# A change to a kernel

A Trainium2 kernel in raw Bass. Each change is traced through the code before it is run; then its result is given, and at the end why.

## The inputs

From the reference program:

~~~python
D_MODEL = 1024
BATCH = 1
SEQ = 128
DEPTH = 2
DEC_BATCH = 1
DEC_SEQ = 512
PAST_LEN = 256
GRID_W = 64
MIX_WIDTH = D_MODEL
ATT_WIDTH = MIX_WIDTH // 2
CONV_WIDTH = MIX_WIDTH - ATT_WIDTH
N_ATT_HEADS = 4
V_HEAD_DIM = ATT_WIDTH // N_ATT_HEADS
QK_HEAD_DIM = V_HEAD_DIM // 2
N_CONV_GROUPS = 8
CONV_K = 3
ROPE_BASE = 10000.0
D_FF = 2816
N_EXPERTS = 8
TOP_K = 2
D_FF_EXPERT = 1408
N_DENSE = (DEPTH + 1) // 2
N_MOE = DEPTH // 2
N_MOD = 6
Q_BLOCK = 128
NORM_EPS = 1e-6
IN_COLS = 3 * ATT_WIDTH + 3 * CONV_WIDTH
kernel_name = 'hybrid_diffattn_shortconv_prefix_dit_step'
_drawn_inputs = setup_inputs
def setup_inputs(seed: int = 0) -> dict:
    key = jax.random.key(seed)
    ks = jax.random.split(key, 21)
    f32 = jnp.float32
    def nrm(k, shape, s):
        return jax.random.normal(k, shape, f32) * s
    return {
        'x_prompt': nrm(ks[0], (BATCH, SEQ, D_MODEL), 1.0),
        'x_sample': nrm(ks[1], (DEC_BATCH, DEC_SEQ, D_MODEL), 1.0),
        'cache_k': nrm(ks[2], (DEC_BATCH, DEPTH, PAST_LEN, N_ATT_HEADS, 2, QK_HEAD_DIM), 1.0),
        'cache_v': nrm(ks[3], (DEC_BATCH, DEPTH, PAST_LEN, N_ATT_HEADS, V_HEAD_DIM), 1.0),
        'c': nrm(ks[4], (DEC_BATCH, D_MODEL), 1.0),
        'c_ctx': nrm(ks[5], (D_MODEL,), 1.0),
        'w_ada': nrm(ks[6], (DEPTH, D_MODEL, N_MOD * D_MODEL), 0.5 * D_MODEL ** -0.5),
        'b_ada': nrm(ks[7], (DEPTH, N_MOD * D_MODEL), 0.01),
        'norm_mix_g': 1.0 + nrm(ks[8], (DEPTH, D_MODEL), 0.02),
        'norm_ffn_g': 1.0 + nrm(ks[9], (DEPTH, D_MODEL), 0.02),
        'w_in': nrm(ks[10], (DEPTH, D_MODEL, IN_COLS), D_MODEL ** -0.5),
        'lambda_qk': nrm(ks[11], (DEPTH, 4, QK_HEAD_DIM), 0.1),
        'subln_g': 1.0 + nrm(ks[12], (DEPTH, V_HEAD_DIM), 0.02),
        'conv_w': nrm(ks[13], (DEPTH, CONV_K, CONV_WIDTH), CONV_K ** -0.5),
        'w_out': nrm(ks[14], (DEPTH, MIX_WIDTH, D_MODEL), MIX_WIDTH ** -0.5),
        'w_gu_dense': nrm(ks[15], (N_DENSE, D_MODEL, 2 * D_FF), D_MODEL ** -0.5),
        'w_down_dense': nrm(ks[16], (N_DENSE, D_FF, D_MODEL), D_FF ** -0.5),
        'w_router': nrm(ks[17], (N_MOE, D_MODEL, N_EXPERTS), D_MODEL ** -0.5),
        'w_gu_moe': nrm(ks[18], (N_MOE, N_EXPERTS, D_MODEL, 2 * D_FF_EXPERT), D_MODEL ** -0.5),
        'w_down_moe': nrm(ks[19], (N_MOE, N_EXPERTS, D_FF_EXPERT, D_MODEL), D_FF_EXPERT ** -0.5),
        'final_g': 1.0 + nrm(ks[20], (D_MODEL,), 0.02),
    }
def setup_inputs(seed=0):
    import zlib
    import numpy as np
    out = dict(_drawn_inputs(seed))
    spreads = {}
    factors = {'norm_mix_g': 2.804,
     'norm_ffn_g': 3.576,
     'subln_g': 24.885,
     'final_g': 8.812,
     'cache_k': 8.0,
     'cache_v': 8.0}
    for name, (base, spread) in spreads.items():
        noise = np.random.default_rng([zlib.crc32(name.encode()), seed]).standard_normal(out[name].shape)
        drawn = base * np.exp(spread * noise) if base else spread * noise
        out[name] = __import__('jax').numpy.asarray(drawn.astype(out[name].dtype))
    for name, factor in factors.items():
        out[name] = (out[name] * factor).astype(out[name].dtype)
    return out
~~~

## The kernel

This version passes the check below. Parts that the changes do not touch are left out, as marked.

~~~python
from contextlib import ExitStack
import concourse.bass as bass
from concourse import mybir
P = 128
D = 1024
KB = D // P
CTX, LAT, PAST = 128, 512, 256
T = CTX + LAT
HALF = T // 2
TT = T // P
NKEY = LAT + PAST
KCOLS = T + PAST
KT = KCOLS // P
LAYERS = 2
HEADS, QK, VH = 4, 64, 128
CONV_BLOCKS = 4
EXPERTS = 8
CAP = 256
ROUNDS = -(-T // CAP)
ST = CAP // P
FF = 1408
FB = FF // P
EPS = 1e-6
CHUNK = 8 * P
RAW, SPLIT = 6, 3
ADA_CH, IN_CH, OUT_CH, UNIT_CH = 48, 24, 8, 33
LAM_INIT = [0.8 - 0.6 * 2.718281828459045 ** (-0.3 * l) for l in range(LAYERS)]
SWAP = [(i + 16) % 32 for i in range(32)]
# ... lines 29 to 32 left out
ALU = mybir.AluOpType
ACT = mybir.ActivationFunctionType
AX = mybir.AxisListType.X
SEGMENTS = [(0, slice(0, CTX), slice(0, CTX), 0), (0, slice(CTX, HALF), slice(CTX, HALF), 1),
            (1, slice(0, HALF), slice(HALF, T), 1)]
TOKENS_OF = [(slice(0, CTX), 0), (slice(CTX, T), 1)]
def unit_groups():
    groups = []
    for c in range(2 * FB):
        groups.append((c, c, True, True, [(i, i) for i in range(KB)]))
    pieces = [(d, k) for d in range(KB) for k in range(FB)]
    for c in range(FB):
        part = [(i, *pieces[8 * c + i]) for i in range(8)]
        for d in sorted({p[1] for p in part}):
            mine = [(i, k) for i, dd, k in part if dd == d]
            groups.append((2 * FB + c, 2 * FB + d, mine[0][0] == 0, mine[-1][1] == FB - 1, mine))
    return groups
UNIT = unit_groups()
EXPERT = [("gather", i, i, None) for i in range(2)] + [("turn", i, 2 + i, None) for i in range(ST)] \
    + [("scatter", d, 4 + d, None) for d in range(KB)] + [("gu", c, 12 + c, c) for c in range(2 * FB)] \
    + [("down", k, 34, 2 * FB + k) for k in range(FB)]
EXPERT_BLOCKS = 36
EXPERT_OPERANDS = 2 + FB + ST
ADA_FIRST = [("rows", 0, k, k) for k in range(KB)] + [("rows", 1, 0, KB), ("turn", 0, 0, None)] \
    + [("rows", 1, k, KB + k) for k in range(1, KB - 1)] + [("norm", 0, 0, None)] \
    + [("rows", 1, KB - 1, 2 * KB - 1), ("spread", 0, 0, None), ("turn", 1, 0, None)]
ADA_BLOCK = {("rows", 0): 0, ("rows", 1): 1, ("turn", 0): 2, ("turn", 1): 3, ("norm", 0): 4, ("spread", 0): 4}
# ... lines 60 to 74 left out
DENSE = mingle([("unit", u, i) for u in range(2) for i in range(len(UNIT))], range(5, 9),
               lambda i: i > 0 and i % len(UNIT) < 2 * FB)
IN_KINDS = [("k", j) for j in range(4)] + [("q", j) for j in range(4)] + [("v", j) for j in range(4)] \
    + [("gc", j) for j in range(4)] + [("xin", j) for j in range(4)] + [("gb", j) for j in range(4)]
IN_SEQ = {l: [] for l in range(LAYERS)}
# ... lines 80 to 86 left out
def numbered(seq):
    out, c = [], 0
    for item in seq:
        has = item[1] == "rows" if item[0] == "ada" else item[0] == "unit" and UNIT[item[2]][2] \
            or item[0] not in ("turn", "unit")
        out.append((item, c if has else None))
        c += has
    return out, c
def blocks_of(seq):
    at, count, out = {}, 0, []
    for item in seq:
        key = item if item[0] == "ada" else (item[1], UNIT[item[2]][1])
        if key not in at:
            at[key] = count
            count += 1
        out.append(at[key])
    return out, count
IN_ITEMS = {l: numbered(IN_SEQ[l]) for l in range(LAYERS)}
DENSE_ITEMS = numbered(DENSE)
DENSE_BLOCKS = blocks_of(DENSE)
def plan():
    at, n, q, g = {}, 0, 0, 0
    for l in range(LAYERS):
# ... lines 110 to 115 left out
        else:
            steps += [("route", 0, 3 + TT, 3 + TT),
                      ("ffn", ROUNDS * EXPERTS * UNIT_CH, ROUNDS * EXPERTS * len(EXPERT),
                       ROUNDS * EXPERTS * EXPERT_BLOCKS),
                      ("last", 0, KB, KB)]
        for name, dn, dq, dg in steps:
            at[l, name] = (n, q, g)
            n, q, g = n + dn, q + dq, g + dg
    at["final"] = (n, q, g)
    return at
AT = plan()
NORM_AT = [(0, ADA_FIRST.index(("norm", 0, 0, None)), ADA_BLOCK["norm", 0]), AT[0, "norm2"], AT[1, "norm1"],
           AT[1, "norm2"], AT["final"]]
SPREAD_AT = [ADA_FIRST.index(("spread", 0, 0, None))] + [_at[1] + 1 for _at in NORM_AT[1:]]
STEPS = [(h, t, 0, CTX) if t == 0 else (h, t, CTX, NKEY) for h in range(HEADS) for t in range(TT)]
NS = len(STEPS)
def hybrid_step(nc, xT, condT, ada_w, in_w, out_w, gu_w, down_w, router_w, b_ada, g_mix, g_ffn, g_fin, lam_qk,
                subln, conv_w, kcT, vc, cos, sin, ident, iota, below, moe_down_w, y, newk, newv):
    with ExitStack() as ctx:
        def sb(name, shape, dt=F32, c=ctx):
            return c.enter_context(nc.sbuf_tensor(name, shape, dt))
        def sem(name):
            return ctx.enter_context(nc.semaphore(name))
        x = sb("x", [P, KB, T])
        a_hi = sb("a_hi", [P, KB, T], F32R)
        a_lo = sb("a_lo", [P, KB, T], F32R)
        raw = sb("raw", [P, RAW, CHUNK])
        w_hi = sb("w_hi", [P, SPLIT, CHUNK], F32R)
        w_lo = sb("w_lo", [P, SPLIT, CHUNK], F32R)
        st = sb("st", [P, 2, T])
        tt = sb("tt", [P, 2, T])
        sq = sb("sq", [P, 2, T])
# ... lines 148 to 153 left out
        ones = sb("ones", [P, P])
        idn = sb("idn", [P, P])
        cond = sb("cond", [P, KB, 2])
        cs = sb("cs", [P, KB, 2])
# ... lines 158 to 163 left out
        gfin = sb("gfin", [P, KB])
        lq = sb("lq", [P, LAYERS, 4 * QK])
        lp = sb("lp", [P, 2 * QK])
        lsum = sb("lsum", [P, 2])
        lexp = sb("lexp", [P, 2])
# ... lines 169 to 189 left out
        before = sb("before", [P, TT + 1, EXPERTS])
# ... lines 191 to 198 left out
            kT = sb("kT", [P, HEADS, KCOLS], c=mix)
            qT = sb("qT", [P, HEADS, T], c=mix)
# ... lines 201 to 203 left out
            pT = sb("pT", [P, 2, NKEY], c=mix)
            with ExitStack() as vs:
                vT = sb("vT", [P, HEADS, T], c=vs)
            pr = sb("pr", [P, 2, 2, NKEY], c=mix)
# ... lines 208 to 225 left out
        ps = ctx.enter_context(nc.psum_tensor("ps", [P, 4, 2, 512], F32))
        S = ps[:, 0:3].rearrange("p a b c -> p a (b c)")
        PT = ps[:, 3].rearrange("p b c -> p (b c)")[:, 0:NKEY]
        OT = ps[:, 3, 1, NKEY - 512:512].rearrange("p (a b) -> p a b", a=2)
# ... lines 230 to 253 left out
        ahi_done = sem("ahi_done")
        alo_done = sem("alo_done")
        kq_raw = sem("kq_raw")
        kq_ready = sem("kq_ready")
        vt_ready = sem("vt_ready")
        gcx_ready = sem("gcx_ready")
        conv_ready = sem("conv_ready")
        vtok_ready = sem("vtok_ready")
        row_done = sem("row_done")
        lam_sum = sem("lam_sum")
        lam_exp = sem("lam_exp")
        scores_done = sem("scores_done")
        max_done = sem("max_done")
        exp_done = sem("exp_done")
        comb_done = sem("comb_done")
        tr_done = sem("tr_done")
        pt_ready = sem("pt_ready")
        pv_done = sem("pv_done")
        att_ready = sem("att_ready")
        att_sq = sem("att_sq")
        att_root = sem("att_root")
        att_norm = sem("att_norm")
        silu_done = sem("silu_done")
        t_done = sem("t_done")
        dv_ready = sem("dv_ready")
        ev_ready = sem("ev_ready")
        lgT_ready = sem("lgT_ready")
        mask_ready = sem("mask_ready")
        most_ready = sem("most_ready")
        gates_set = sem("gates_set")
        gates_hi = sem("gates_hi")
        gates_ready = sem("gates_ready")
# ... lines 286 to 307 left out
        def _(sp):
            def load(n, src, it=0, per=0):
                if n >= RAW:
                    sp.wait_ge(lo_done, n - RAW + 1 + per * it)
                sp.dma_start(raw[:, n % RAW, :], src).then_inc(raw_full[n % RAW], 16)
            def load_cache(l):
                sp.dma_start(kT[:, :, T:KCOLS], kcT[l]).then_inc(cache_in[l], 16)
                sp.dma_start(vtok[:, TT:KT, :], vc[l]).then_inc(cache_in[l], 16)
            sp.dma_start(cond[:], condT).then_inc(cond_in, 16)
# ... lines 317 to 328 left out
            for l in range(LAYERS):
                w = 0
                for item, c in IN_ITEMS[l][0]:
                    if c == RAW:
# ... lines 333 to 335 left out
                        else:
                            sp.wait_ge(pv_done, l * NS)
                            sp.wait_ge(mm_done, AT[l, "norm1"][1])
                        load_cache(l)
# ... lines 340 to 348 left out
                sp.wait_ge(kq_raw, 8 * l + 4)
                sp.dma_start(newk[l], kT[:, :, 0:CTX]).then_inc(k_out, 16)
                sp.wait_ge(vt_ready, 4 * (l + 1))
                sp.dma_start(newv[l], vT[:, :, 0:CTX]).then_inc(v_out, 16)
# ... lines 353 to 363 left out
                    def experts(first):
                        with sp.Fori(0, EXPERTS // 2) as it:
                            for c in range(2, 2 * UNIT_CH + 2):
                                u, cc = c // UNIT_CH, c % UNIT_CH
                                e = 2 * it + u
                                src = gu_w[2 * FB * (2 + e) + cc] if cc < 2 * FB else moe_down_w[e, cc - 2 * FB]
                                load(n + c, src, first + it, 2 * UNIT_CH)
# ... lines 371 to 384 left out
        def _(pe):
            def open_block(g, it=0, per=0):
                if g >= 4:
                    pe.wait_ge(blk_free, g - 3 + per * it)
            def product(out, wsl, opnd_hi, opnd_lo, first, last):
                s, i = wsl
                whi = w_hi[:, s, i * P:(i + 1) * P]
                wlo = w_lo[:, s, i * P:(i + 1) * P]
                for w, o, f, e in ((whi, opnd_hi, first, False), (whi, opnd_lo, False, False),
                                   (wlo, opnd_hi, False, last)):
                    for hf in range(2):
                        ins = nc.tensor.matmul(out[:, hf, 0:HALF], w, o[:, hf * HALF:(hf + 1) * HALF],
                                               start=f, stop=e)
                return ins
            def project_out(l, opnd):
                n0, q0, g0 = AT[l, "out"]
                order = [4, 5, 6, 7, 0, 1, 2, 3]
                two_blocks([(n0, g0), (n0 + 1, g0 + 1)], opnd, order, HEADS, KB)
                for c in range(2, OUT_CH):
                    pe.wait_ge(lo_done, n0 + c + 1)
                    open_block(g0 + c)
                    for j, k in enumerate(order):
                        ins = product(ps[:, (g0 + c) % 4], ((n0 + c) % SPLIT, k), a_hi[:, k, :], a_lo[:, k, :],
                                      j == 0, j == KB - 1)
                    ins.then_inc(mm_done, 1)
            def sums_of(g, col, parts):
                for t in range(TT):
                    for squares in parts:
                        ins = nc.tensor.matmul(ps[:, g % 4, 0, col + t:col + t + 1], squares[:, t * P:(t + 1) * P],
                                               ones[:, 0:1], start=squares is parts[0], stop=squares is parts[-1])
                ins.then_inc(mm_done, 1)
            def spread(g, d):
                for hf in range(2):
                    ins = nc.tensor.matmul(ps[:, g % 4, hf, 0:HALF], ones[:], d[:, hf * HALF:(hf + 1) * HALF],
                                           start=True, stop=True)
                ins.then_inc(mm_done, 1)
            def norm_sums(i):
                n0, q0, g0 = NORM_AT[i]
                open_block(g0)
                pe.wait_ge(ss_add, KB * (i + 1))
                sums_of(g0, 0, [ss[:], sq[:, (KB - 1) % 2, :]])
            def norm_spread(i):
                pe.wait_ge(diag_ready, i + 1)
                spread(NORM_AT[i][2], diag[:].rearrange("p t c -> p (t c)"))
            def weigh_conditions(n, g, first, last):
                pe.wait_ge(lo_done, n + 1)
                k = first[1]
                for w in (w_hi, w_lo):
                    for hf in range(2):
                        ins = nc.tensor.matmul(ps[:, g % 4, hf, :], cs4[:, k, :],
                                               w[:, n % SPLIT, hf * 512:(hf + 1) * 512],
                                               start=(first[0] and w is w_hi), stop=(last and w is w_lo))
                ins.then_inc(mm_done, 1)
            def turn_rows(g, count):
                pe.wait_ge(row_done, count)
                open_block(g)
                for j in range(KB):
                    ins = nc.tensor.transpose(ps[:, g % 4, 0, 4 * j:4 * j + 4], mrow[0:4, j * P:(j + 1) * P],
                                              idn[0:4, 0:4])
                ins.then_inc(mm_done, 1)
            def two_blocks(blocks, opnd, order, j0=0, j1=KB):
                if j0 == 0:
                    for n, g in blocks:
                        pe.wait_ge(lo_done, n + 1)
                        open_block(g)
                for j in range(j0, j1):
                    k = order[j]
                    pe.wait_ge(alo_done, opnd + j + 1)
                    for n, g in blocks:
                        ins = product(ps[:, g % 4], (n % SPLIT, k), a_hi[:, k, :], a_lo[:, k, :], j == 0, j == KB - 1)
                        if j == KB - 1:
                            ins.then_inc(mm_done, 1)
            pe.wait_ge(ones_set, 1)
            for l in range(LAYERS):
# ... lines 459 to 477 left out
                for b, (item, c) in enumerate(IN_ITEMS[l][0]):
                    if b < 2:
                        continue
                    kind, j = item[0], item[1]
                    if kind == "ada":
                        if c is None:
                            turn_rows(g0 + b, item[2] + 1)
                        else:
                            open_block(g0 + b)
                            weigh_conditions(n0 + c, g0 + b, (True, item[3]), True)
                        continue
                    if kind != "turn":
                        pe.wait_ge(lo_done, n0 + c + 1)
                    open_block(g0 + b)
                    if kind == "turn":
                        pe.wait_ge(vt_ready, 4 * l + j + 1)
                        for t in range(TT):
                            ins = nc.tensor.transpose(ps[:, (g0 + b) % 4, t // 4, (t % 4) * P:(t % 4 + 1) * P],
                                                      vT[:, j, t * P:(t + 1) * P], idn[:])
                    else:
                        for k in range(KB):
                            ins = product(ps[:, (g0 + b) % 4], ((n0 + c) % SPLIT, k), a_hi[:, k, :], a_lo[:, k, :],
                                          k == 0, k == KB - 1)
                    ins.then_inc(mm_done, 1)
                if l == 0:
                    pe.wait_ge(late_in, 16 * 10)
                pe.wait_ge(blk_free, g0 + len(IN_SEQ[l]))
                pe.wait_ge(kq_ready, 8 * (l + 1))
                pe.wait_ge(cache_in[l], 32)
                pe.wait_ge(vtok_ready, 4 * (l + 1))
                def scores(m):
                    if m >= 2 * NS:
                        return
                    h, t, k0, nk = STEPS[m // 2]
                    s = m % 2
                    if m >= 3:
                        pe.wait_ge(exp_done, 2 * l * NS + m - 2)
                    for c0 in range(0, nk, 512):
                        c1 = min(nk, c0 + 512)
                        ins = nc.tensor.matmul(S[:, m % 3, c0:c1], qT[QK * s:QK * (s + 1), h, t * P:(t + 1) * P],
                                               kT[QK * s:QK * (s + 1), h, k0 + c0:k0 + c1],
                                               start=True, stop=True)
                    ins.then_inc(scores_done, 1)
                def weigh_values(i):
                    h, t, k0, nk = STEPS[i]
                    pe.wait_ge(pt_ready, l * NS + i + 1)
                    for j in range(nk // P):
                        ins = nc.tensor.matmul(OT[:, i % 2, :], vtok[:, k0 // P + j, h * VH:(h + 1) * VH],
                                               pT[:, i % 2, j * P:(j + 1) * P], start=(j == 0), stop=(j == nk // P - 1))
                    ins.then_inc(pv_done, 1)
                for m in range(3):
                    scores(m)
                for i, (h, t, k0, nk) in enumerate(STEPS):
                    scores(2 * i + 3)
                    if i > 0:
                        weigh_values(i - 1)
                    scores(2 * i + 4)
                    pe.wait_ge(comb_done, l * NS + i + 1)
                    if i > 0:
                        pe.wait_ge(att_ready, l * NS + i)
                    for j in range(nk // P):
                        ins = nc.tensor.transpose(PT[:, j * P:(j + 1) * P], pr[:, i % 2, 0, j * P:(j + 1) * P], idn[:])
                    ins.then_inc(tr_done, 1)
                weigh_values(NS - 1)
                n0, q0, g0 = AT[l, "sub"]
                pe.wait_ge(att_ready, (l + 1) * NS)
                pe.wait_ge(pt_ready, (l + 1) * NS)
                pe.wait_ge(exp_done, 2 * (l + 1) * NS)
                on0, oq0, og0 = AT[l, "out"]
                first = [(on0, og0), (on0 + 1, og0 + 1)]
                order = [4, 5, 6, 7, 0, 1, 2, 3]
                for h in range(HEADS):
                    pe.wait_ge(att_sq, HEADS * l + h + 1)
                    sums_of(g0, TT * h, [sq[:, h % 2, :]])
                    if h % 2:
                        two_blocks(first, operand[l, "cat"], order, h - 1, h + 1)
                for h in range(HEADS):
                    pe.wait_ge(att_diag, HEADS * l + h + 1)
# ... lines 556 to 562 left out
                if l % 2 == 0:
                    two_blocks([(n0, g0), (n0 + 1, g0 + 1)], operand[l, "h2"], list(range(KB)))
                    for i, (item, c) in enumerate(DENSE_ITEMS[0]):
                        if i < 2:
                            continue
                        g = g0 + DENSE_BLOCKS[0][i]
                        if item[0] == "ada":
                            if c is None:
                                turn_rows(g, item[2] + 1)
                            else:
                                open_block(g)
                                weigh_conditions(n0 + c, g, (True, item[3]), True)
                            continue
                        u = item[1]
                        uc, b, new_chunk, end, pieces = UNIT[item[2]]
# ... lines 578 to 619 left out
                    def scatter(g, d, u, j=0, per=None):
                        for st_ in range(ST):
                            for part in (ey_hi, ey_lo):
                                for hf in range(2):
                                    ins = nc.tensor.matmul(ps[:, g % 4, hf, 0:HALF], part[:, st_, d * P:(d + 1) * P],
                                                           selT[:, u, st_, hf * HALF:(hf + 1) * HALF],
                                                           start=(st_ == 0 and part is ey_hi),
                                                           stop=(st_ == ST - 1 and part is ey_lo))
                        ins.then_inc(mm_done, 1)
# ... lines 629 to 686 left out
                    def experts(first):
                        with pe.Fori(0, EXPERTS // 2) as it:
                            for u in range(2):
                                expert(u, it, first + it)
# ... lines 691 to 708 left out
        def _(act):
            def split_hi(n, q, it=0, pern=0, perq=0):
                s = n % SPLIT
                act.wait_ge(raw_full[n % RAW], 16 * (n // RAW + 1) + 16 * (pern // RAW) * it)
                if q > 0:
                    act.wait_ge(mm_done, q + perq * it)
                nc.scalar.activation(w_hi[:, s, :], raw[:, n % RAW, :], ACT.Copy).then_inc(hi_done, 1)
            def square(i, kb, dst_sem=sq_done):
                m = KB * i + kb
                if i == 0:
                    act.wait_ge(x_in[kb], 16)
                else:
                    act.wait_ge(x_new, KB * (i - 1) + kb + 1)
                if m >= 2:
                    act.wait_ge(ss_add, m - 1)
                nc.scalar.activation(sq[:, m % 2, :], x[:, kb, :], ACT.Square).then_inc(dst_sem, 1)
            def root(i, width):
                n0, q0, g0 = NORM_AT[i]
                act.wait_ge(mm_done, q0 + 1)
                nc.scalar.activation(rms[:, 0, :], ps[:, g0 % 4, 0, 0:TT], ACT.Sqrt,
                                     bias=eps[:, 0:1], scale=1.0 / width).then_inc(root_done, 1)
            def modulate(i, opnd):
                l, which = i // 2, i % 2
                act.wait_ge(mod_ready, 2 * l + which + 1)
                for kb in range(KB):
# ... lines 734 to 744 left out
                    act.wait_ge(h_done, KB * i + kb + 1)
                    nc.scalar.activation(a_hi[:, kb, :], tt[:, kb % 2, :], ACT.Copy).then_inc(ahi_done, 1)
            def take_rows(grp, g0):
                nc.scalar.activation(mrow[0:4, :].rearrange("p (a b) -> p a b", a=2),
                                     ps[0:4, (g0 + ADA_BLOCK["rows", grp]) % 4, :, :], ACT.Copy).then_inc(row_done, 1)
            split_hi(0, 0)
            split_hi(1, 0)
            act.wait_ge(cond_in, 16)
            nc.scalar.activation(cs[:], cond[:], ACT.Silu).then_inc(silu_c, 1)
            act.wait_ge(silu_c, 1)
            nc.scalar.activation(cs4[:, :, 0:2], cs[:], ACT.Copy).then_inc(cs_hi, 1)
            for l in range(LAYERS):
                if l == 0:
# ... lines 758 to 775 left out
                for b, (item, c) in enumerate(IN_ITEMS[l][0]):
# ... lines 777 to 780 left out
                    if kind in ("k", "q", "v", "gc"):
                        act.wait_ge(mm_done, q0 + b + 1)
                        buf = {"k": kT, "q": qT, "v": vT, "gc": gcx}[kind]
                        if kind == "v" and j == 0 and l:
                            act.wait_ge(tr_done, l * NS)
                        if kind == "k" and j == 0 and l:
                            act.wait_ge(k_out, 16 * l)
                        nc.scalar.activation(buf[:, j, 0:T].rearrange("p (a b) -> p a b", a=2), src, ACT.Copy,
                                             scale=QK ** -0.5 if kind == "q" else 1.0)\
                            .then_inc({"k": kq_raw, "q": kq_raw, "v": vt_ready, "gc": gcx_ready}[kind], 1)
                act.wait_ge(lam_sum, l + 1)
# ... lines 792 to 794 left out
                def exponentials(m):
                    i, s = m // 2, m % 2
                    nk = STEPS[i][3]
                    act.wait_ge(max_done, 2 * l * NS + m + 1)
                    if i >= 2:
                        act.wait_ge(tr_done, l * NS + i - 1)
                    nc.scalar.activation(pr[:, i % 2, s, 0:nk], S[:, m % 3, 0:nk], ACT.Exp,
                                         bias=nbias[:, m % 4:m % 4 + 1], accum_out=rsum[:, i % 2, s:s + 1])\
                        .then_inc(exp_done, 1)
                def take_output(i):
                    h, t, _, _ = STEPS[i]
                    act.wait_ge(pv_done, l * NS + i + 1)
                    nc.scalar.activation(att[:, h, t * P:(t + 1) * P], OT[:, i % 2, :], ACT.Copy).then_inc(att_ready, 1)
                def take_transposed(i):
                    nk = STEPS[i][3]
                    act.wait_ge(tr_done, l * NS + i + 1)
                    if i >= 2:
                        act.wait_ge(pv_done, l * NS + i - 1)
                    nc.scalar.activation(pT[:, i % 2, 0:nk], PT[:, 0:nk], ACT.Copy).then_inc(pt_ready, 1)
                for i in range(NS):
                    exponentials(2 * i)
                    if i >= 1:
                        take_transposed(i - 1)
                    exponentials(2 * i + 1)
                    if i >= 1:
                        take_output(i - 1)
                    if i % 5 == 0:
                        j = i // 5
                        act.wait_ge(conv_ready, 4 * l + j + 1)
                        nc.scalar.activation(a_hi[:, 4 + j, :], gcx[:, j, :], ACT.Copy).then_inc(ahi_done, 1)
                def square_head(h):
                    act.wait_ge(att_ready, l * NS + (h + 1) * TT)
                    if h >= 2:
                        act.wait_ge(mm_done, AT[l, "sub"][1] + h - 1)
                    nc.scalar.activation(sq[:, h % 2, :], att[:, h, :], ACT.Square).then_inc(att_sq, 1)
                for h in range(2):
                    square_head(h)
                take_transposed(NS - 1)
                take_output(NS - 1)
                n0, q0, g0 = AT[l, "sub"]
                for h in range(2, HEADS):
                    square_head(h)
                act.wait_ge(mm_done, q0 + HEADS)
                nc.scalar.activation(rms[:].rearrange("p h t -> p (h t)"), ps[:, g0 % 4, 0, 0:HEADS * TT], ACT.Sqrt,
                                     bias=eps[:, 0:1], scale=1.0 / VH).then_inc(att_root, 1)
                for h in range(HEADS):
                    act.wait_ge(att_norm, HEADS * l + h + 1)
                    nc.scalar.activation(a_hi[:, h, :], att[:, h, :], ACT.Copy).then_inc(ahi_done, 1)
                n0, q0, g0 = AT[l, "out"]
                for c in range(OUT_CH):
                    split_hi(n0 + c + 2, q0 + c)
                    square(2 * l + 1, c)
                root(2 * l + 1, D)
                modulate(2 * l + 1, operand[l, "h2"])
                n0, q0, g0 = AT[l, "ffn"]
                if l % 2 == 0:
                    for i, (item, c) in enumerate(DENSE_ITEMS[0]):
                        if c is not None:
                            split_hi(n0 + c + 2, q0 + i)
                        if item[0] == "ada":
                            continue
                        u = item[1]
                        _, b, _, end, _ = UNIT[item[2]]
                        if not end:
                            continue
                        f, ff = b // 2, u * FB + b // 2
                        if b >= 2 * FB:
# ... lines 862 to 870 left out
                        else:
                            act.wait_ge(t_done, ff + 1)
                            nc.scalar.activation(act_hi[:, f, :], tt[:, f % 2, :], ACT.Copy).then_inc(ahi_done, 1)
                else:
                    rn, rq, rg = AT[l, "route"]
                    act.wait_ge(mm_done, rq + 1)
                    nc.scalar.activation(lgT[:].rearrange("p (a b) -> p a b", a=2), ps[0:EXPERTS, rg % 4, :, 0:HALF],
                                         ACT.Copy).then_inc(lgT_ready, 1)
                    for b in (1, 3):
                        act.wait_ge(mm_done, rq + b + 1)
                        nc.scalar.activation(ht_hi[:, 0 if b == 1 else 1, :].rearrange("p (a b) -> p a b", a=2),
                                             ps[:, (rg + b) % 4], ACT.Copy).then_inc(ahi_done, 1)
                    act.wait_ge(dv_ready, 1)
                    nc.scalar.activation(ev[:], dv[:], ACT.Exp).then_inc(ev_ready, 1)
                    for b in range(4, 2 + TT):
                        act.wait_ge(mm_done, rq + b + 1)
                        nc.scalar.activation(ht_hi[:, b - 2, :].rearrange("p (a b) -> p a b", a=2),
                                             ps[:, (rg + b) % 4], ACT.Copy).then_inc(ahi_done, 1)
                    act.wait_ge(gates_set, 1)
                    nc.scalar.activation(grouped[:, :, :, 0], gates[:], ACT.Copy).then_inc(gates_hi, 1)
                    def expert(u, it, now):
                        nn, qq, gg = n0 + u * UNIT_CH, q0 + u * len(EXPERT), g0 + u * EXPERT_BLOCKS
                        pern, perq = 2 * UNIT_CH, 2 * len(EXPERT)
                        ff = FC0 + u * FB
                        for j, (kind, i, b, c) in enumerate(EXPERT):
# ... lines 896 to 898 left out
                            if kind == "gather":
                                act.wait_ge(mm_done, qq + j + 1 + perq * now)
                                nc.scalar.activation(hg_hi[:, 4 * i:4 * i + 4, :].rearrange("p (a k) c -> p a (k c)", a=2),
                                                     ps[:, slot], ACT.Copy).then_inc(ahi_done, 1)
                            elif kind == "turn":
                                act.wait_ge(mm_done, qq + j + 1 + perq * now)
# ... lines 905 to 914 left out
                            elif kind == "gu":
                                f = i // 2
                                act.wait_ge(t_done, ff + f + 1 + 2 * FB * now)
                                nc.scalar.activation(ea_hi[:, f, :], tt[:, f % 2, 0:CAP], ACT.Copy).then_inc(ahi_done, 1)
                            elif kind == "down" and i == FB - 1:
                                act.wait_ge(mm_done, qq + j + 1 + perq * now)
# ... lines 921 to 925 left out
                    def experts(first):
                        with act.Fori(0, EXPERTS // 2) as it:
                            for u in range(2):
                                expert(u, it, first + it)
# ... lines 930 to 962 left out
        def _(dve):
            chain = [0]
            def link(ins):
                chain[0] += 1
                ins.then_inc(dve_step, 1)
                dve.wait_ge(dve_step, chain[0])
            def split_lo(n, it=0, pern=0):
                s = n % SPLIT
                dve.wait_ge(hi_done, n + 1 + pern * it)
                nc.vector.tensor_tensor(w_lo[:, s, :], raw[:, n % RAW, :], w_hi[:, s, :].bitcast(F32), ALU.subtract)\
                    .then_inc(lo_done, 1)
            def lo_part(dst, full, hi, done):
                dve.wait_ge(ahi_done, done)
                nc.vector.tensor_tensor(dst, full, hi.bitcast(F32), ALU.subtract).then_inc(alo_done, 1)
            def reciprocal_root(i):
                dve.wait_ge(root_done, i + 1)
                link(nc.vector.reciprocal(rms[:, 0, :], rms[:, 0, :]))
                diagonal(diag[:], 0).then_inc(diag_ready, 1)
            def diagonal(dst, h):
                return nc.vector.tensor_tensor(dst, idn[:].unsqueeze(1).broadcast_to([P, TT, P]),
                                               rms[:, h, :].unsqueeze(2).broadcast_to([P, TT, P]), ALU.mult)
            def halves(a):
                return a.rearrange("p (a b) -> p a b", a=2)
# ... lines 986 to 1002 left out
            def residual(l, g, gate, d, x_sem=None):
                for n, (hf, cols, toks, c) in enumerate(SEGMENTS):
                    ins = nc.vector.scalar_tensor_tensor(x[:, d, toks], ps[:, g % 4, hf, cols],
                                                         mods[:, l, gate * KB + d, c:c + 1], x[:, d, toks],
                                                         op0=ALU.mult, op1=ALU.add)
                ins.then_inc(blk_free, 1)
                if x_sem is not None:
                    dve.wait_ge(blk_free, g + 1)
                    dve.sem_inc(x_sem, 1)
# ... lines 1012 to 1039 left out
            def lambda_sums(l):
                link(nc.vector.tensor_tensor(lp[:, 0:QK], lq[:, l, 0:QK], lq[:, l, QK:2 * QK], ALU.mult))
                link(nc.vector.tensor_tensor(lp[:, QK:], lq[:, l, 2 * QK:3 * QK], lq[:, l, 3 * QK:], ALU.mult))
                nc.vector.tensor_reduce(lsum[:], lp[:].rearrange("p (a b) -> p a b", a=2), AX, ALU.add)\
                    .then_inc(lam_sum, 1)
                link(nc.vector.tensor_scalar(subgs[:, l:l + 1], subg[:, l:l + 1], 1.0 - LAM_INIT[l], None,
                                             ALU.mult))
# ... lines 1047 to 1053 left out
            for l in range(LAYERS):
# ... lines 1055 to 1079 left out
                for b, (item, c) in enumerate(IN_ITEMS[l][0]):
# ... lines 1081 to 1098 left out
                    if kind in ("k", "q"):
                        buf = kT if kind == "k" else qT
                        kq = 8 * l + (0 if kind == "k" else 4) + j + 1
                        dve.wait_ge(kq_raw, kq)
# ... lines 1103 to 1124 left out
                                                                op0=ALU.mult, op1=ALU.add))
                            link(nc.vector.scalar_tensor_tensor(cv[:, lo:hi - 1], gcx[:, j, lo + 1:hi],
                                                                convw[:, l, 2, j:j + 1], cv[:, lo:hi - 1],
                                                                op0=ALU.mult, op1=ALU.add))
                        dve.wait_ge(mm_done, q0 + b + 1)
                        link(nc.vector.tensor_tensor(gcx[:, j, :].rearrange("p (a b) -> p a b", a=2),
                                                     cv.rearrange("p (a b) -> p a b", a=2), src, ALU.mult))
                        dve.sem_inc(blk_free, 1)
                        dve.sem_inc(conv_ready, 1)
                dve.wait_ge(lam_exp, l + 1)
                link(nc.vector.tensor_tensor(nlam[:], lexp[:, 1:2], lexp[:, 0:1], ALU.subtract))
                link(nc.vector.tensor_scalar(nlam[:], nlam[:], LAM_INIT[l], None, ALU.subtract))
                def row_max(m):
                    if m >= 2 * NS:
                        return
                    dve.wait_ge(scores_done, 2 * l * NS + m + 1)
                    nc.vector.tensor_reduce(nbias[:, m % 4:m % 4 + 1], S[:, m % 3, 0:STEPS[m // 2][3]], AX, ALU.max,
                                            negate=True).then_inc(max_done, 1)
                for m in range(3):
                    row_max(m)
                for i, (h, t, k0, nk) in enumerate(STEPS):
                    b = i % 2
                    dve.wait_ge(exp_done, 2 * (l * NS + i + 1))
                    link(nc.vector.reciprocal(rinv[:, b, :], rsum[:, b, :]))
                    link(nc.vector.tensor_scalar(pr[:, b, 1, 0:nk], pr[:, b, 1, 0:nk], rinv[:, b, 1:2], nlam[:, 0:1],
                                                 ALU.mult, ALU.mult))
                    nc.vector.scalar_tensor_tensor(pr[:, b, 0, 0:nk], pr[:, b, 0, 0:nk], rinv[:, b, 0:1],
                                                   pr[:, b, 1, 0:nk], op0=ALU.mult, op1=ALU.add)\
                        .then_inc(comb_done, 1)
                    row_max(2 * i + 3)
                    row_max(2 * i + 4)
# ... lines 1156 to 1162 left out
                for h in range(-2, HEADS):
# ... lines 1164 to 1170 left out
                    if h < 0:
                        continue
                    if h:
                        lo_part(a_lo[:, h - 1, :], att[:, h - 1, :], a_hi[:, h - 1, :], operand[l, "cat"] + 4 + h)
# ... lines 1175 to 1215 left out
                else:
                    rn, rq, rg = AT[l, "route"]
                    def token_lo(b):
                        t = 0 if b == 1 else b - 2
                        dve.wait_ge(ahi_done, operand[l, "h2"] + t + 1)
                        nc.vector.tensor_tensor(ht_lo[:, t, :].rearrange("p (a b) -> p a b", a=2), ps[:, (rg + b) % 4],
                                                ht_hi[:, t, :].bitcast(F32).rearrange("p (a b) -> p a b", a=2),
                                                ALU.subtract).then_inc(alo_done, 1)
                        dve.wait_ge(alo_done, operand[l, "h2"] + t + 1)
                        dve.sem_inc(blk_free, 1)
# ... lines 1226 to 1272 left out
                    def selection(e, count):
                        nc.vector.tensor_copy(rcol[:], rank[:, :, e]).then_inc(rcol_set, 1)
                        dve.wait_ge(rcol_set, count + 1)
                        for t in range(TT):
                            ins = nc.vector.tensor_scalar(sel[:, t, :], iot[:], rcol[:, t:t + 1], None, ALU.is_equal)
                        ins.then_inc(sel_ready, 1)
                    def expert(u, it, now):
# ... lines 1280 to 1283 left out
                        for j, (kind, i, b, c) in enumerate(EXPERT):
# ... lines 1285 to 1321 left out
                            elif kind == "down" and i == FB - 1:
                                for st_ in range(ST):
                                    done = oo + 2 + FB + st_ + 1 + pero * now
                                    dve.wait_ge(ahi_done, done)
                                    for hf in range(2):
                                        cols = slice(512 * hf, 512 * (hf + 1))
# ... lines 1328 to 1331 left out
                                    ins.then_inc(alo_done, 1)
                                    dve.wait_ge(alo_done, done)
                                    dve.sem_inc(blk_free, 1)
                    def experts(first):
                        with dve.Fori(0, EXPERTS // 2) as it:
                            for u in range(2):
                                expert(u, it, first + it)
# ... lines 1339 to 1364 left out
def kernel(**inputs):
# ... lines 1366 to 1368 left out
    def arr(a):
        return np.ascontiguousarray(a)
    def cols(w):
        *lead, k, n = w.shape
        w = w.reshape(*lead, k // P, P, n // P, P)
        r = len(lead)
        return arr(w.transpose(*range(r), r + 2, r + 1, r, r + 3)).reshape(*lead, n // P, P, k)
    I = {k: np.asarray(v) for k, v in inputs.items()}
# ... lines 1377 to 1395 left out
    def feat(a):
        a = a.reshape(*a.shape[:-1], -1, P)
        return arr(np.moveaxis(a, -1, 0))
# ... lines 1399 to 1420 left out
    args = [nc.dram_tensor(n, a.shape, mybir.dt.from_np(a.dtype), kind="ExternalInput").ap()
            for n, a in arrays.items()]
    outs = [("y", (P, KB, T)), ("newk", (LAYERS, P, HEADS, CTX)), ("newv", (LAYERS, P, HEADS, CTX))]
    args += [nc.dram_tensor(n, s, F32, kind="ExternalOutput").ap() for n, s in outs]
# ... lines 1425 to 1431 left out
~~~

## The check

Each version is built for the chip and then run in the instruction-level simulator with its race detector on. The run must end, and the outputs must be finite and agree with the reference within bounds. A version can fail by a data race, a semaphore race, a deadlock, NaN or inf, wrong values, a read of memory that it has not written, or a refusal by the build. The simulator fills memory that was never written with NaN and refuses most reads of bytes that still belong to an earlier tile. The race detector takes semaphore waits and drains, with what follows from them, as order. Queue order serves between TensorE's matmuls and transposes, except in the row-tile case below; on another engine it does not order a compute instruction's write after an earlier compute instruction's read, whatever the distance. It also counts as data races, when nothing orders them, two engines on one PSUM bank and 32-partition quadrant, reads included; two matmuls from different row tiles of one tiling mode into one bank and quadrant; and two Pool instructions in which different Q7 cores both read or both write the same 16 partitions, the cores being counted from each operand's start partition. A wait on an engine's compute instruction covers its earlier compute instructions. Most reads of SBUF or PSUM bytes last written under another tensor's name are refused, padding included.

## Change 1, to the kernel above

~~~diff
--- before.py
+++ after.py
@@ -129,6 +129,9 @@
 SPREAD_AT = [ADA_FIRST.index(("spread", 0, 0, None))] + [_at[1] + 1 for _at in NORM_AT[1:]]
 STEPS = [(h, t, 0, CTX) if t == 0 else (h, t, CTX, NKEY) for h in range(HEADS) for t in range(TT)]
 NS = len(STEPS)
+def tails(i):
+    return sum(nk > 512 for _, _, _, nk in STEPS[:i + 1])
+TAILS = tails(NS - 1)
 def hybrid_step(nc, xT, condT, ada_w, in_w, out_w, gu_w, down_w, router_w, b_ada, g_mix, g_ffn, g_fin, lam_qk,
                 subln, conv_w, kcT, vc, cos, sin, ident, iota, below, moe_down_w, y, newk, newv):
     with ExitStack() as ctx:
@@ -266,7 +269,10 @@
         max_done = sem("max_done")
         exp_done = sem("exp_done")
         comb_done = sem("comb_done")
+        scores_even = sem("scores_even")
         tr_done = sem("tr_done")
+        tr_tail = sem("tr_tail")
+        pt_tail = sem("pt_tail")
         pt_ready = sem("pt_ready")
         pv_done = sem("pv_done")
         att_ready = sem("att_ready")
@@ -505,19 +511,22 @@
                 pe.wait_ge(kq_ready, 8 * (l + 1))
                 pe.wait_ge(cache_in[l], 32)
                 pe.wait_ge(vtok_ready, 4 * (l + 1))
-                def scores(m):
-                    if m >= 2 * NS:
-                        return
-                    h, t, k0, nk = STEPS[m // 2]
-                    s = m % 2
-                    if m >= 3:
-                        pe.wait_ge(exp_done, 2 * l * NS + m - 2)
-                    for c0 in range(0, nk, 512):
-                        c1 = min(nk, c0 + 512)
-                        ins = nc.tensor.matmul(S[:, m % 3, c0:c1], qT[QK * s:QK * (s + 1), h, t * P:(t + 1) * P],
-                                               kT[QK * s:QK * (s + 1), h, k0 + c0:k0 + c1],
-                                               start=True, stop=True)
-                    ins.then_inc(scores_done, 1)
+                def scores(*ms):
+                    todo = []
+                    for m in ms:
+                        if m >= 2 * NS:
+                            continue
+                        if m >= 3:
+                            pe.wait_ge(exp_done, 2 * l * NS + m - 2)
+                        nk = STEPS[m // 2][3]
+                        todo += [(c0, m, min(nk, c0 + 512), min(nk, c0 + 512) == nk) for c0 in range(0, nk, 512)]
+                    for c0, m, c1, last in sorted(todo):
+                        h, t, k0, nk = STEPS[m // 2]
+                        rows = slice(QK * (m % 2), QK * (m % 2 + 1))
+                        ins = nc.tensor.matmul(S[:, m % 3, c0:c1], qT[rows, h, t * P:(t + 1) * P],
+                                               kT[rows, h, k0 + c0:k0 + c1], start=True, stop=True)
+                        if last:
+                            ins.then_inc(scores_done if m % 2 else scores_even, 1)
                 def weigh_values(i):
                     h, t, k0, nk = STEPS[i]
                     pe.wait_ge(pt_ready, l * NS + i + 1)
@@ -525,19 +534,27 @@
                         ins = nc.tensor.matmul(OT[:, i % 2, :], vtok[:, k0 // P + j, h * VH:(h + 1) * VH],
                                                pT[:, i % 2, j * P:(j + 1) * P], start=(j == 0), stop=(j == nk // P - 1))
                     ins.then_inc(pv_done, 1)
-                for m in range(3):
-                    scores(m)
+                def turn_weights(i, j0, j1, done):
+                    for j in range(j0, j1):
+                        ins = nc.tensor.transpose(PT[:, j * P:(j + 1) * P], pr[:, i % 2, 0, j * P:(j + 1) * P], idn[:])
+                    ins.then_inc(done, 1)
+                scores(0, 1)
+                scores(2)
                 for i, (h, t, k0, nk) in enumerate(STEPS):
-                    scores(2 * i + 3)
-                    if i > 0:
-                        weigh_values(i - 1)
-                    scores(2 * i + 4)
+                    scores(2 * i + 3, 2 * i + 4)
                     pe.wait_ge(comb_done, l * NS + i + 1)
                     if i > 0:
-                        pe.wait_ge(att_ready, l * NS + i)
-                    for j in range(nk // P):
-                        ins = nc.tensor.transpose(PT[:, j * P:(j + 1) * P], pr[:, i % 2, 0, j * P:(j + 1) * P], idn[:])
-                    ins.then_inc(tr_done, 1)
+                        pe.wait_ge(pt_ready, l * NS + i)
+                    if i > 1:
+                        pe.wait_ge(att_ready, l * NS + i - 1)
+                    if nk > 512:
+                        turn_weights(i, 4, nk // P, tr_tail)
+                    turn_weights(i, 0, min(4, nk // P), tr_done)
+                    if i > 0:
+                        if nk > 512:
+                            pe.wait_ge(pt_tail, TAILS * l + tails(i))
+                        weigh_values(i - 1)
+                pe.wait_ge(att_ready, l * NS + NS - 1)
                 weigh_values(NS - 1)
                 n0, q0, g0 = AT[l, "sub"]
                 pe.wait_ge(att_ready, (l + 1) * NS)
@@ -807,17 +824,21 @@
                     nc.scalar.activation(att[:, h, t * P:(t + 1) * P], OT[:, i % 2, :], ACT.Copy).then_inc(att_ready, 1)
                 def take_transposed(i):
                     nk = STEPS[i][3]
-                    act.wait_ge(tr_done, l * NS + i + 1)
                     if i >= 2:
                         act.wait_ge(pv_done, l * NS + i - 1)
-                    nc.scalar.activation(pT[:, i % 2, 0:nk], PT[:, 0:nk], ACT.Copy).then_inc(pt_ready, 1)
+                    if nk > 512:
+                        act.wait_ge(tr_tail, TAILS * l + tails(i))
+                        nc.scalar.activation(pT[:, i % 2, 512:nk], PT[:, 512:nk], ACT.Copy).then_inc(pt_tail, 1)
+                    act.wait_ge(tr_done, l * NS + i + 1)
+                    nc.scalar.activation(pT[:, i % 2, 0:min(nk, 512)], PT[:, 0:min(nk, 512)], ACT.Copy)\
+                        .then_inc(pt_ready, 1)
                 for i in range(NS):
                     exponentials(2 * i)
                     if i >= 1:
                         take_transposed(i - 1)
                     exponentials(2 * i + 1)
-                    if i >= 1:
-                        take_output(i - 1)
+                    if i >= 2:
+                        take_output(i - 2)
                     if i % 5 == 0:
                         j = i // 5
                         act.wait_ge(conv_ready, 4 * l + j + 1)
@@ -830,6 +851,7 @@
                 for h in range(2):
                     square_head(h)
                 take_transposed(NS - 1)
+                take_output(NS - 2)
                 take_output(NS - 1)
                 n0, q0, g0 = AT[l, "sub"]
                 for h in range(2, HEADS):
@@ -1137,7 +1159,7 @@
                 def row_max(m):
                     if m >= 2 * NS:
                         return
-                    dve.wait_ge(scores_done, 2 * l * NS + m + 1)
+                    dve.wait_ge(scores_done if m % 2 else scores_even, l * NS + m // 2 + 1)
                     nc.vector.tensor_reduce(nbias[:, m % 4:m % 4 + 1], S[:, m % 3, 0:STEPS[m // 2][3]], AX, ALU.max,
                                             negate=True).then_inc(max_done, 1)
                 for m in range(3):
~~~

### Trace

1. The diff, hunk by hunk.
 - `tails(i)` counts the steps up to i with nk > 512; `TAILS` is the total.
 - Three new semaphores: `scores_even`, `tr_tail`, `pt_tail`.
 - `scores(*ms)` takes one or two m, waits first, then issues matmuls sorted by c0. Even m signals `scores_even`, odd m `scores_done`. Touches `S`, `qT`, `kT`.
 - PE loop: transposes split into a tail (j 4..5) and a head (j 0..3). `weigh_values(i - 1)` moves behind them, with waits on `pt_ready`, `att_ready`, `pt_tail`.
 - ACT `take_transposed` becomes two copies. `take_output` lags by one more step, and a trailing `take_output(NS - 2)` is added.
 - DVE `row_max` waits on the semaphore of its parity.

2. Geometry. `ps` is [P, 4, 2, 512] fp32, so each (a, b) pair is one 2 KiB bank. `S[:, s]` holds banks 2s and 2s+1, for s = 0..2. `PT` is columns 0..767 of banks 6 and 7: the head is bank 6, the tail is columns 0..255 of bank 7. `OT` is columns 256..511 of bank 7, in two 128-column slots. Tail and `OT` share a bank, so every PE write to bank 7 must be ordered against every ACT read of it.

3. Constants. NS = 20. t = 0 at i = 0, 5, 10, 15, with nk = 128; all others have nk = 768. TAILS = 16; tails(0) = 0, tails(1) = 1, tails(4) = tails(5) = 4, tails(19) = 16. A step with a tail adds one to `tr_tail` and one to `pt_tail`, so after step i both equal 16l + tails(i). The waits name that value.

4. Order in `scores`. For (3, 4): wait `exp_done` 1, then 2, then issue (0,3), (0,4), then (512,3), (512,4). Pair (9, 10) has nk 768 and 128: (0,9), (0,10, last), (512,9, last). Here m = 10 may signal before m = 9. Would that mislead `row_max`? Each parity has its own semaphore: `row_max(9)` waits `scores_done` l*20+5, `row_max(10)` waits `scores_even` l*20+6. Each parity increments 20 times a layer, always in the order of m, so the counts are exact. In a pair, `last` marks the final chunk of that m.

5. Can two row tiles meet in one bank? Odd m uses partitions 64..127, even m 0..63. Consecutive m have different m % 3, hence different banks. m and m − 3 share a slot with opposite parity, but m waits `exp_done` m − 2, which means exp(m − 3) is done. That exp waited `max_done`, and that `row_max` waited for the scores of m − 3. The same wait orders the DVE and ACT reads of the slot. `nbias[m % 4]` is rewritten after scores(m), which follows exp(m − 3) and so exp(m − 4). Closed.

6. Does waiting for both before issuing either deadlock? Step i waits `exp_done` 2i + 2, so exp(2i + 1), which is in ACT iteration i. It needs scores 2i + 1, issued at PE step i − 1 (or before the loop), and `row_max(2i + 1)` from DVE step i − 1. Ahead of it on ACT stands `take_transposed(i - 1)`, which needs transposes of PE step i − 1. Nothing needs PE step i. Closed.

7. Bank 7 at a middle trip, i = 7. PE waits `comb_done` 8, `pt_ready` 7 (copies of step 6, tail included since ACT issues it earlier and a wait covers it), and `att_ready` 6 (`take_output(5)`). Who else could be reading bank 7? `take_output(6)` waits `pv_done` 7, from `weigh_values(6)`, which comes later in this same step. So the tail transposes meet no reader. They signal `tr_tail`; ACT reads bank 7 for the tail and signals `pt_tail`. PE meanwhile writes the head in bank 6. Then `pe.wait_ge(pt_tail, ...)` with tails(7) = 6 holds `weigh_values(6)` until the bank 7 read is over. While it writes `OT`, ACT reads only bank 6 for the head. At step 8 `att_ready` 7 stands before the next bank 7 write.

8. Steps without a tail. At i = 5 only one transpose goes into bank 6, and `weigh_values(4)` writes bank 7 with no `pt_tail` wait. The step 4 tail read is covered by `pt_ready` 5, and `take_output(3)` by `att_ready` 4. `take_transposed(5)` reads bank 6 alone. At i = 1 there is no `att_ready` wait, and no `OT` reader exists yet in the layer; the layer's start waits `blk_free` for all older blocks. Closed.

9. Bank 6: the step i + 1 head is written after `pt_ready` l*20+i+1, hence after the step i head copy. Closed by that wait.

10. Does a tail transpose damage an open `OT` accumulation? The Trainium skill's PSUM page says a first-flag write clears a bank's written bits, not its data. `weigh_values` starts and stops its group (`start=(j == 0)`) without a transpose between, so no group is open when the bits are cleared. `OT` data from `weigh_values(i - 2)` was already copied, by `att_ready` l*20+i−1.

11. `pT`: `take_transposed(i)` writes slot i % 2 after `pv_done` l*20+i−1, which is `weigh_values(i - 2)`, the slot's last reader. The wait now precedes both copies. `weigh_values(i - 1)` waits `pt_ready` l*20+i, signalled by the head copy after the tail copy on the same engine. All 768 columns are then written. `pr` is rewritten by exp of step i after `tr_done` l*20+i−1; the head of a step is issued after its tail, and the PE page says matmuls complete in program order within the full-row transposes. So `tr_done` covers the tail also, including the `act.wait_ge(tr_done, l * NS)` before `vT` in layer 1.

12. Deadlock around `pt_tail`. PE step i needs `take_transposed(i)` in ACT iteration i + 1, behind exp(2i + 2). Scores 2i + 2 were issued in step i − 1, and exp's `tr_done` l*20+i is from step i − 1. `take_output(i - 2)` in iteration i needs `weigh_values(i - 2)` from PE step i − 1, whose own `pt_tail` comes from `take_transposed(i - 1)`, earlier in iteration i. `pv_done` l*20+i−1 in `take_transposed(i)` is also step i − 1. Step i's `att_ready` and `pt_ready` come from ACT iteration i, `comb_done` from exp(2i + 1). No cycle.

13. The end, i = 19. `scores(41, 42)` issues nothing. PE transposes and waits `pt_tail` 16l+16. On ACT, `square_head(0)` and `(1)` need `att_ready` 5 and 10; 18 have been reached. `take_transposed(19)` waits `pv_done` 19's predecessor, 18, from `weigh_values(17)` at step 18. Then `weigh_values(18)` runs, `take_output(18)` gives `att_ready` 19, PE passes its new wait, `weigh_values(19)` runs, and `take_output(19)` gives 20. `square_head(3)` waits 20, later on ACT. Closed.

14. Left-out lines: DVE lines 1156 to 1162 sit after the row maxima. If they wait on ACT's work of iteration i, that work needs only PE up to step i − 1 plus exp(2i + 1), so it comes no later than before. Whether a left-out line uses `scores_done` cannot be seen. `load_cache` waits `pv_done`, which follows all exps and so all scores. No SBUF is added; the new operands are plain slices on PE and ACT, legal for PSUM.

15. Weighing: no fault was found. The riskiest new access is `weigh_values(i - 1)` writing `OT` in bank 7 next to ACT's tail copy from the same bank; it is closed by `pe.wait_ge(pt_tail, TAILS * l + tails(i))`, with `att_ready` l*20+i−1 covering the other reader. The forecast is a pass; what remains is in unseen lines.

Verdict before the run: it passes the check (chance of passing: 88 in 100).

### Result

The version passed the check. It also gave the right result on a Trainium2 chip.

## Why change 1 passed

A near version failed with a data race:

~~~text
PsumBankConflict: PSUM bank conflict (core 0): Activation READ(ps) and the earlier PE WRITE(ps) both use PSUM bank 7, partitions 0-31, and nothing orders them: the earlier instruction is PE instruction #1656 and engine Activation is only synchronized with PE instructions through #1650.
Prior Instruction I-3790 :  PE Matmult out=[dt.float32@ps_set+3968:[[4096, 128], [1, 128]]] in=[dt.float32@pT_set+1408:[[1536, 128], [1, 128]], dt.float32@vtok_set+3456:[[3584, 128], [1, 128]]] start_tensor_calc=False stop_tensor_calc=True tile_size=(128, 128) tile_position=(0, 0)  update:S[pv_done]++1
[cut]
~~~

From that version to this one:

~~~diff
--- before.py
+++ after.py
@@ -555,4 +555,5 @@
                             pe.wait_ge(pt_tail, TAILS * l + tails(i))
                         weigh_values(i - 1)
+                pe.wait_ge(att_ready, l * NS + NS - 1)
                 weigh_values(NS - 1)
                 n0, q0, g0 = AT[l, "sub"]
~~~

The easiest place to break is the last call, `weigh_values(NS - 1)`. `OT` slots 0 and 1 lie together in PSUM bank 7, so PE may not fill slot 1 while Activation still copies slot 0. The deciding rule is in the Trainium skill's PSUM page and in the message: two engines on one bank and quadrant need an order, even at different addresses.

Before the change, step 19 waited `pe.wait_ge(att_ready, l * NS + i)`, count 19 in layer 0, which covers `take_output(18)`. The change delays the copies by one step (`take_output(i - 2)`, then `take_output(NS - 2)` after the loop), so step 19's wait reaches only 18. The added `pe.wait_ge(att_ready, l * NS + NS - 1)` restores 19.

The near version differs only by that line. Its message names a PE write at `ps_set+3968`, which is `OT` slot 1, from `pT_set+1408` (slot 1, j = 5) and `vtok_set+3456` (head 3, key tile 6). Only steps 17 and 19 fit, and the loop's wait covers 17. The pair is `weigh_values(19)` against `take_output(18)`: that is the one copy which the added wait newly puts before the write. The numbers fit, since Activation is synchronized through #1650, and #1656 is six later, the six matmuls of one `weigh_values` call. The printed part of the message gives neither the reader's id nor the layer. The near version on a chip: not run.

The trace in hindsight. The forecast was right. Steps 7, 8 and 13 decided it: they follow `att_ready` through the middle, the short steps and the end. Step 13 counts the new wait correctly (`take_output(18)` gives 19, then `weigh_values(19)` runs) but tests it only for deadlock; the bank 7 race which that wait prevents is never stated for the last call. Step 15 ranks the tail copy and `pt_tail` as riskiest, whereas the near run broke on the output copy. Step 14 rests on left-out lines, for DVE waits after the row maxima and for other users of `scores_done`; the pass settles both for the simulator.

To carry over. When a PSUM copy-out is moved one step later in a software pipeline and the matching wait is loosened by one, check the call after the loop separately: it gets no loop wait, and the two slots share a bank.
